# Redistribution of the pre-norm row scaling (the `xn` tiles) between the Scalar and Vector engines in the fused output-projection and norm tail

A Trainium2 kernel in raw Bass, reviewed for correctness before it was run.

## The reference

~~~python
import math
import jax
import jax.numpy as jnp
from jax import lax
import numpy as np
D_MODEL = 1024
BATCH = 1
SEQ = 512
DEPTH = 2
GRID_W = 64
CTX_LEN = 256
ROPE_THETA = 10000.0
Q_BLOCK = 128
EPS = 1e-6
CHUNK = 128
A_GROUPS = 4
A_GROUP_DIM = D_MODEL // 8
D_A = A_GROUPS * A_GROUP_DIM
B_HEADS = 8
B_KV_HEADS = 2
B_HEAD_DIM = 128
EV_A_END = 2 * D_A
EV_Q_END = EV_A_END + B_HEADS * B_HEAD_DIM
EV_K_END = EV_Q_END + B_KV_HEADS * B_HEAD_DIM
EV_IN = EV_K_END + B_KV_HEADS * B_HEAD_DIM
EV_OUT = D_A + B_HEADS * B_HEAD_DIM
D_C = D_MODEL // 2
CONV_W = 31
MLA_HEADS = 8
MLA_NOPE = 128
MLA_ROPE = 64
MLA_V = 128
Q_LORA = D_MODEL // 2
KV_LORA = D_MODEL // 4
OD_C_END = 2 * D_C
OD_Q_END = OD_C_END + Q_LORA
OD_IN = OD_Q_END + KV_LORA + MLA_ROPE
OD_OUT = D_C + MLA_HEADS * MLA_V
D_FF = 2816
FFN_CONV_W = 3
kernel_name = "hybrid_gmlp_gqa_conformer_mla_convffn_dit"
def rmsnorm(x, g):
    xf = x.astype(jnp.float32)
    y = xf * lax.rsqrt(jnp.mean(xf * xf, axis=-1, keepdims=True) + EPS)
    return (y * g.astype(jnp.float32)).astype(x.dtype)
def layernorm(x, g, b):
    xf = x.astype(jnp.float32)
    mu = jnp.mean(xf, axis=-1, keepdims=True)
    xc = xf - mu
    y = xc * lax.rsqrt(jnp.mean(xc * xc, axis=-1, keepdims=True) + EPS)
    return (y * g.astype(jnp.float32) + b.astype(jnp.float32)).astype(x.dtype)
def dwconv(x, w, b):
    k = w.shape[0]
    y = lax.conv_general_dilated(
        x, w[:, None, :].astype(x.dtype), window_strides=(1,),
        padding=[(k // 2, k // 2)], dimension_numbers=('NWC', 'WIO', 'NWC'),
        feature_group_count=x.shape[-1])
    return y + b.astype(x.dtype)
def axial_rope_tables(row, col, d_rot):
    n_freq = d_rot // 4
    freq = ROPE_THETA ** (-jnp.arange(n_freq, dtype=jnp.float32) / n_freq)
    ang = jnp.concatenate([row[:, None] * freq, col[:, None] * freq], axis=-1)
    return jnp.cos(ang), jnp.sin(ang)
def apply_rope(x, cos, sin):
    b, n, h, d = x.shape
    xp = x.reshape(b, n, h, d // 2, 2)
    x0, x1 = xp[..., 0], xp[..., 1]
    cs = cos[None, :, None, :].astype(x.dtype)
    sn = sin[None, :, None, :].astype(x.dtype)
    return jnp.stack([x0 * cs - x1 * sn, x0 * sn + x1 * cs], axis=-1).reshape(b, n, h, d)
def block_attention(q, k, v, scale):
    b, n, g, r, dq = q.shape
    nb = n // Q_BLOCK
    qb = jnp.moveaxis(q.reshape(b, nb, Q_BLOCK, g, r, dq), 1, 0)
    def one_block(q_blk):
        s = jnp.einsum('bqgrd,bkgd->bgrqk', q_blk, k, preferred_element_type=jnp.float32) * scale
        p = jax.nn.softmax(s, axis=-1).astype(v.dtype)
        return jnp.einsum('bgrqk,bkgd->bqgrd', p, v)
    o = lax.map(one_block, qb)
    return jnp.moveaxis(o, 0, 1).reshape(b, n, g * r * v.shape[-1])
def spatial_gating(z, ln_g, ln_b, w_s, b_s):
    z = jax.nn.gelu(z)
    u, v = jnp.split(z, 2, axis=-1)
    v = layernorm(v, ln_g, ln_b)
    b, n, _ = v.shape
    vb = v.reshape(b, n // CHUNK, CHUNK, A_GROUPS, A_GROUP_DIM)
    s = jnp.einsum('gpq,bnqgd->bnpgd', w_s, vb) + b_s.T[:, :, None]
    return u * s.reshape(b, n, D_A)
def conformer_conv(z, conv_w, conv_b, ln_g, ln_b):
    a, gt = jnp.split(z, 2, axis=-1)
    h = dwconv(a * jax.nn.sigmoid(gt), conv_w, conv_b)
    return jax.nn.silu(layernorm(h, ln_g, ln_b))
def mla_q(z_q, g_cq, w_uq, cos, sin):
    b, n, _ = z_q.shape
    q = (rmsnorm(z_q, g_cq) @ w_uq).reshape(b, n, MLA_HEADS, MLA_NOPE + MLA_ROPE)
    if cos is None:
        return q
    return jnp.concatenate([q[..., :MLA_NOPE], apply_rope(q[..., MLA_NOPE:], cos, sin)], axis=-1)
def mla_kv(z_kv, g_ckv, w_ukv, cos, sin):
    b, n, _ = z_kv.shape
    kv = (rmsnorm(z_kv[..., :KV_LORA], g_ckv) @ w_ukv).reshape(b, n, MLA_HEADS, MLA_NOPE + MLA_V)
    k_rope = z_kv[..., KV_LORA:].reshape(b, n, 1, MLA_ROPE)
    if cos is not None:
        k_rope = apply_rope(k_rope, cos, sin)
    k = jnp.concatenate([kv[..., :MLA_NOPE], jnp.broadcast_to(k_rope, (b, n, MLA_HEADS, MLA_ROPE))], axis=-1)
    return k, kv[..., MLA_NOPE:]
def even_mixer(h_lat, h_ctx, w_in, a_ln, w_s, b_s, qk_g, w_out, cos, sin, with_ctx_out):
    b, n, _ = h_lat.shape
    l = h_ctx.shape[1]
    rep = B_HEADS // B_KV_HEADS
    scale = B_HEAD_DIM ** -0.5
    kvw = B_KV_HEADS * B_HEAD_DIM
    zc_kv = h_ctx @ w_in[:, EV_Q_END:]
    k_ctx = rmsnorm(zc_kv[..., :kvw].reshape(b, l, B_KV_HEADS, B_HEAD_DIM), qk_g[1])
    v_ctx = zc_kv[..., kvw:].reshape(b, l, B_KV_HEADS, B_HEAD_DIM)
    z = h_lat @ w_in
    a_lat = spatial_gating(z[..., :EV_A_END], a_ln[0], a_ln[1], w_s, b_s)
    q = apply_rope(rmsnorm(z[..., EV_A_END:EV_Q_END].reshape(b, n, B_HEADS, B_HEAD_DIM), qk_g[0]), cos, sin)
    k = apply_rope(rmsnorm(z[..., EV_Q_END:EV_K_END].reshape(b, n, B_KV_HEADS, B_HEAD_DIM), qk_g[1]), cos, sin)
    v = z[..., EV_K_END:].reshape(b, n, B_KV_HEADS, B_HEAD_DIM)
    att = block_attention(q.reshape(b, n, B_KV_HEADS, rep, B_HEAD_DIM),
                          jnp.concatenate([k_ctx, k], axis=1), jnp.concatenate([v_ctx, v], axis=1), scale)
    o_lat = jnp.concatenate([a_lat, att], axis=-1) @ w_out
    if not with_ctx_out:
        return o_lat, None
    zc = h_ctx @ w_in[:, :EV_Q_END]
    a_ctx = spatial_gating(zc[..., :EV_A_END], a_ln[0], a_ln[1], w_s, b_s)
    q_ctx = rmsnorm(zc[..., EV_A_END:].reshape(b, l, B_HEADS, B_HEAD_DIM), qk_g[0])
    att_ctx = block_attention(q_ctx.reshape(b, l, B_KV_HEADS, rep, B_HEAD_DIM), k_ctx, v_ctx, scale)
    o_ctx = jnp.concatenate([a_ctx, att_ctx], axis=-1) @ w_out
    return o_lat, o_ctx
def odd_mixer(h_lat, h_ctx, w_in, conv_w, conv_b, c_ln, g_cq, g_ckv, w_uq, w_ukv, w_out, cos, sin, with_ctx_out):
    scale = (MLA_NOPE + MLA_ROPE) ** -0.5
    k_ctx, v_ctx = mla_kv(h_ctx @ w_in[:, OD_Q_END:], g_ckv, w_ukv, None, None)
    z = h_lat @ w_in
    c_lat = conformer_conv(z[..., :OD_C_END], conv_w, conv_b, c_ln[0], c_ln[1])
    q = mla_q(z[..., OD_C_END:OD_Q_END], g_cq, w_uq, cos, sin)
    k, v = mla_kv(z[..., OD_Q_END:], g_ckv, w_ukv, cos, sin)
    att = block_attention(q[:, :, :, None, :], jnp.concatenate([k_ctx, k], axis=1),
                          jnp.concatenate([v_ctx, v], axis=1), scale)
    o_lat = jnp.concatenate([c_lat, att], axis=-1) @ w_out
    if not with_ctx_out:
        return o_lat, None
    zc = h_ctx @ w_in[:, :OD_Q_END]
    c_ctx_o = conformer_conv(zc[..., :OD_C_END], conv_w, conv_b, c_ln[0], c_ln[1])
    q_ctx = mla_q(zc[..., OD_C_END:], g_cq, w_uq, None, None)
    att_ctx = block_attention(q_ctx[:, :, :, None, :], k_ctx, v_ctx, scale)
    o_ctx = jnp.concatenate([c_ctx_o, att_ctx], axis=-1) @ w_out
    return o_lat, o_ctx
def conv_ffn(h, w_in, conv_w, conv_b, w_out):
    z = h @ w_in
    g = dwconv(z[..., :D_FF], conv_w, conv_b)
    return (jax.nn.silu(g) * z[..., D_FF:]) @ w_out
def setup_inputs(seed: int = 0) -> dict:
    key = jax.random.key(seed)
    ks = iter(jax.random.split(key, 40))
    ne, no = (DEPTH + 1) // 2, DEPTH // 2
    def nrm(shape, scale):
        return jax.random.normal(next(ks), shape, jnp.float32) * scale
    def gain(shape):
        return 1.0 + nrm(shape, 0.05)
    return dict(
        x=nrm((BATCH, SEQ, D_MODEL), 1.0),
        c=nrm((BATCH, D_MODEL), 1.0),
        ctx=nrm((BATCH, CTX_LEN, D_MODEL), 1.0),
        c_ctx=nrm((D_MODEL,), 1.0),
        mod_w=nrm((DEPTH, D_MODEL, 6 * D_MODEL), 0.5 * D_MODEL ** -0.5),
        mod_b=nrm((DEPTH, 6 * D_MODEL), 0.02),
        norm_g=gain((DEPTH, 4, D_MODEL)),
        ffn_w_in=nrm((DEPTH, D_MODEL, 2 * D_FF), D_MODEL ** -0.5),
        ffn_conv_w=nrm((DEPTH, FFN_CONV_W, D_FF), FFN_CONV_W ** -0.5),
        ffn_conv_b=nrm((DEPTH, D_FF), 0.02),
        ffn_w_out=nrm((DEPTH, D_FF, D_MODEL), D_FF ** -0.5),
        ev_w_in=nrm((ne, D_MODEL, EV_IN), D_MODEL ** -0.5),
        ev_a_ln=jnp.stack([gain((ne, D_A)), nrm((ne, D_A), 0.02)], axis=1),
        ev_w_s=nrm((ne, A_GROUPS, CHUNK, CHUNK), CHUNK ** -0.5),
        ev_b_s=1.0 + nrm((ne, A_GROUPS, CHUNK), 0.1),
        ev_qk_g=gain((ne, 2, B_HEAD_DIM)),
        ev_w_out=nrm((ne, EV_OUT, D_MODEL), EV_OUT ** -0.5),
        od_w_in=nrm((no, D_MODEL, OD_IN), D_MODEL ** -0.5),
        od_conv_w=nrm((no, CONV_W, D_C), CONV_W ** -0.5),
        od_conv_b=nrm((no, D_C), 0.02),
        od_c_ln=jnp.stack([gain((no, D_C)), nrm((no, D_C), 0.02)], axis=1),
        od_g_cq=gain((no, Q_LORA)),
        od_g_ckv=gain((no, KV_LORA)),
        od_w_uq=nrm((no, Q_LORA, MLA_HEADS * (MLA_NOPE + MLA_ROPE)), Q_LORA ** -0.5),
        od_w_ukv=nrm((no, KV_LORA, MLA_HEADS * (MLA_NOPE + MLA_V)), KV_LORA ** -0.5),
        od_w_out=nrm((no, OD_OUT, D_MODEL), OD_OUT ** -0.5),
    )
def reference(x, c, ctx, c_ctx, mod_w, mod_b, norm_g, ffn_w_in, ffn_conv_w, ffn_conv_b, ffn_w_out,
              ev_w_in, ev_a_ln, ev_w_s, ev_b_s, ev_qk_g, ev_w_out,
              od_w_in, od_conv_w, od_conv_b, od_c_ln, od_g_cq, od_g_ckv, od_w_uq, od_w_ukv, od_w_out):
    n = x.shape[1]
    rows = n // GRID_W
    row = jnp.repeat(jnp.arange(rows, dtype=jnp.float32), GRID_W)
    col = jnp.tile(jnp.arange(GRID_W, dtype=jnp.float32), rows)
    cos_b, sin_b = axial_rope_tables(row, col, B_HEAD_DIM)
    cos_d, sin_d = axial_rope_tables(row, col, MLA_ROPE)
    s_c = jax.nn.silu(c)
    s_cc = jax.nn.silu(c_ctx)
    x_lat, x_ctx = x, ctx
    for layer in range(DEPTH):
        more = layer < DEPTH - 1
        m_lat = jnp.split((s_c @ mod_w[layer] + mod_b[layer])[:, None, :], 6, axis=-1)
        m_ctx = jnp.split(s_cc @ mod_w[layer] + mod_b[layer], 6, axis=-1)
        g_pre1, g_post1, g_pre2, g_post2 = norm_g[layer]
        h_lat = rmsnorm(x_lat, g_pre1) * (1 + m_lat[1]) + m_lat[0]
        h_ctx = rmsnorm(x_ctx, g_pre1) * (1 + m_ctx[1]) + m_ctx[0]
        i = layer // 2
        if layer % 2 == 0:
            o_lat, o_ctx = even_mixer(h_lat, h_ctx, ev_w_in[i], ev_a_ln[i], ev_w_s[i], ev_b_s[i],
                                      ev_qk_g[i], ev_w_out[i], cos_b, sin_b, more)
        else:
            o_lat, o_ctx = odd_mixer(h_lat, h_ctx, od_w_in[i], od_conv_w[i], od_conv_b[i], od_c_ln[i],
                                     od_g_cq[i], od_g_ckv[i], od_w_uq[i], od_w_ukv[i], od_w_out[i],
                                     cos_d, sin_d, more)
        x_lat = x_lat + m_lat[2] * rmsnorm(o_lat, g_post1)
        f_lat = conv_ffn(rmsnorm(x_lat, g_pre2) * (1 + m_lat[4]) + m_lat[3],
                         ffn_w_in[layer], ffn_conv_w[layer], ffn_conv_b[layer], ffn_w_out[layer])
        x_lat = x_lat + m_lat[5] * rmsnorm(f_lat, g_post2)
        if more:
            x_ctx = x_ctx + m_ctx[2] * rmsnorm(o_ctx, g_post1)
            f_ctx = conv_ffn(rmsnorm(x_ctx, g_pre2) * (1 + m_ctx[4]) + m_ctx[3],
                             ffn_w_in[layer], ffn_conv_w[layer], ffn_conv_b[layer], ffn_w_out[layer])
            x_ctx = x_ctx + m_ctx[5] * rmsnorm(f_ctx, g_post2)
    return x_lat
_drawn_inputs = setup_inputs
def setup_inputs(seed=0):
    import zlib
    import numpy as np
    out = dict(_drawn_inputs(seed))
    spreads = {}
    factors = {'ffn_conv_b': 7.616,
     'ev_b_s': 2.799,
     'ev_qk_g': 8.0,
     'od_conv_b': 56.976,
     'od_g_cq': 8.0,
     'od_g_ckv': 6.766,
     'od_conv_w': 3.437,
     'od_c_ln': 4.201}
    for name, (base, spread) in spreads.items():
        noise = np.random.default_rng([zlib.crc32(name.encode()), seed]).standard_normal(out[name].shape)
        drawn = base * np.exp(spread * noise) if base else spread * noise
        out[name] = jnp.asarray(drawn.astype(out[name].dtype))
    for name, factor in factors.items():
        out[name] = (out[name] * factor).astype(out[name].dtype)
    return out
~~~

## The kernel before

This version passed the check below.

Parts that the change does not touch are left out, as marked.

~~~python
from contextlib import ExitStack
import numpy as np
import concourse.bass as bass
from concourse import mybir
P = 128
F32 = mybir.dt.float32
F32R = mybir.dt.float32r
ALU = mybir.AluOpType
ACT = mybir.ActivationFunctionType
AX_X = mybir.AxisListType.X
D = 1024
KD = D // P
LAT, CTX = 512, 256
TOK = LAT + CTX
LT, NT = LAT // P, TOK // P
FF = 2816
JF = FF // P
HEADS = 8
SLOT = 2048
EPS = 1e-6
KIB = 1024
N_EVZ, N_OUT, N_FF1, N_FF2, N_ODZ, N_UQ, N_UKV = 10, 6, JF, 12, 8, 3, 2
# ... lines 23 to 33 left out
NSLOT = F21 + N_FF2
MODG = 6 * D // 512
MODT = 4 * MODG
S4W = 68
NGRAN = (2 * MODG - 4) * KD
def build(nc, x, ctx, cvec, wpack, modw, modb, normg, ffcw, rope_ev, rope_od, qkg, aln, wsT, bs,
          odcw, odcln, gcq, gckv, out):
    es = ExitStack()
    with es:
# ... lines 43 to 46 left out
        def sem(name):
            return es.enter_context(nc.semaphore(name))
        R_X, R_HT, R_A = 0, 24 * KIB, 72 * KIB
        R_RAW, R_WH, R_WL, R_MOD, R_GM, R_C = (138 * KIB, 154 * KIB, 170 * KIB, 186 * KIB, 194 * KIB, 202 * KIB)
        X = at("X", R_X, [P, NT, D])
# ... lines 52 to 101 left out
        O = at("O", R_HT + 12 * KIB, [P, NT, D])
# ... lines 103 to 117 left out
        KT = at("KT", R_HT, [P, 2, TOK])
# ... lines 119 to 123 left out
        HALO = 15
        G = at("G", R_A + 24 * KIB, [P, 4, LAT + 2 * HALO])
# ... lines 126 to 132 left out
        KRT = at("KRT", R_A + 63 * KIB, [P, TOK])
        Vod = at("Vod", R_A + 33 * KIB, [P, NT, 1024])
        QTn = at("QTn", R_HT, [P, HEADS, LAT])
        QRT = at("QRT", R_HT + 16 * KIB, [P, 4, LAT])
        KTn = at("KTn", R_HT + 24 * KIB, [P, HEADS, TOK])
        QR = at("QR", R_MOD, [P, LT, 512])
# ... lines 139 to 153 left out
        PS = es.enter_context(nc.psum_tensor("PS", [P, 8, 512], F32))
        MODBANK, SELBANK = 6, 7
# ... lines 156 to 170 left out
        NORMS = {"pre0": NT, "pre1": NT, "pre2": NT, "pre3": LT}
        OUTS = {"evo": (12, NT), "ffo0": (JF, NT), "odo": (12, LT), "ffo1": (JF, LT)}
# ... lines 173 to 276 left out
                .then_inc(m_lo_ready, 1)
        def m_product(pe, q, i=None):
            r, k, more = q % 2, q % KD, (0 if i is None else i)
            pe.wait_ge(m_lo_ready, more * 8 + (q + 1))
            if k == 0:
                pe.wait_ge(m_row_ready, more + (q // KD + 4))
            nc.tensor.matmul(PS[0:S4W, MODBANK, :], s4_wide(k), m_hi[r][:, :], start=k == 0, stop=False)
            nc.tensor.matmul(PS[0:S4W, MODBANK, :], s4_wide(k), m_lo[r][:, :], start=False, stop=k == KD - 1)\
                .then_inc(m_used, 1)
        def m_turn(pe, g, i=None):
            more = 0 if i is None else i
            pe.wait_ge(m_row_ready, more + (g + 1))
            if g > 0:
                pe.wait_ge(m_evac, more + g)
            for j in range(4):
                last = nc.tensor.matmul(PS[:, SELBANK, 2 * j:2 * j + 2], m_row[0:4, j * P:(j + 1) * P], sel[0:4, :],
                                        start=True, stop=True)
            last.then_inc(m_sel_ready, 1)
        def first_bank(g):
            return (MODBANK, 0)[g % 2]
        def m_rows(dve, g, i=None, bank=MODBANK):
            more = 0 if i is None else i
            if g < N_MOD0 // 2:
                dve.wait_ge(w_used, 2 * g + 2)
            else:
                dve.wait_ge(m_used, more * 8 + (g - 3) * KD)
            if g > 0:
                dve.wait_ge(m_sel_ready, more + g)
            nc.vector.tensor_copy(m_row[0:4, :], PS[0:4, bank, :]).then_inc(m_row_ready, 1)
        def m_columns(dve, g, i=None):
            more = 0 if i is None else i
            dve.wait_ge(m_sel_ready, more + (g + 1))
            layer, c0 = g // MODG, 4 * (g % MODG)
            cs = slice(c0, c0 + 4) if i is None else bass.ds(i * 4 + c0, 4)
            nc.vector.tensor_tensor(modc[:, layer, cs, :], PS[:, SELBANK, 0:8].rearrange("p (m s) -> p m s", s=2),
                                    modb_sb[:, layer, cs].unsqueeze(2).to_broadcast([P, 4, 2]), ALU.add).then_inc(m_evac, 1)
        TRB = ((3, 4), (5, 7))
        def pre_bank(k, s):
            return PS[:, TRB[k % 2][s], :]
        def power(pool, st, col, done="rstd", count=1):
            pool.wait_ge(S(st, "mean"), count)
            nc.gpsimd.tensor_tensor(col, col, halfneg[:, 0:col.shape[1]], ALU.pow).then_inc(S(st, done), 1)
        def prenorm_gain(dve, layer, which):
            o = 3 * which
            nc.vector.scalar_tensor_tensor(
                out=prescale[:, :, :], in0=modc[:, layer, (o + 1) * KD:(o + 2) * KD, :], scalar=1.0,
                in1=ng[:, layer, 2 * which, :].unsqueeze(2).to_broadcast([P, KD, 2]), op0=ALU.add, op1=ALU.mult)
        def pre_mean(dve, st, t):
            dve.wait_ge(S(st, "ssq"), since(st, "ssq") + t + 1)
            nc.vector.tensor_scalar(rstd[:, 8 + t:9 + t], ssq[:, 16 + t:17 + t], 1.0 / D, EPS, ALU.mult, ALU.add)\
                .then_inc(S(st, "mean"), 1)
        def pre_xn(dve, st, t):
            dve.wait_ge(S(st, "rstd"), since(st, "rstd") + t + 1)
            nc.vector.tensor_scalar(xn[:, t, :], X[:, t, :], rstd[:, 8 + t:9 + t], None, ALU.mult)\
                .then_inc(S(st, "xn"), 1)
        def prenorm_dve(dve, st, layer, which, tiles):
            o, w = 3 * which, tiles * P
            for k in range(KD):
                dve.wait_ge(S(st, "tr"), since(st, "tr") + k + 1)
                if k >= 2:
                    dve.wait_ge(S(st, "hi"), since(st, "hi") + k - 1)
                    if k % 2:
                        dve.wait_ge(S(st, "lo_odd"), since(st, "lo_odd") + k // 2)
                tmp = pre_tmp[k % 2]
                for s, (a, b) in enumerate(((0, LAT), (LAT, w))[:1 + (w > LAT)]):
                    last = nc.vector.tensor_scalar(tmp[:, a:b], pre_bank(k, s)[:, 0:b - a], prescale[:, k, s:s + 1],
                                                   modc[:, layer, o * KD + k, s:s + 1], ALU.mult, ALU.add)
                last.then_inc(S(st, "aff"), 1)
                if k % 2 == 1:
                    j = k - 1
                    dve.wait_ge(S(st, "hi"), since(st, "hi") + k)
                    nc.vector.tensor_tensor(HTl[:, j, 0:w], pre_tmp[0][:, 0:w], HTh[:, j, 0:w].bitcast(F32),
                                            ALU.subtract).then_inc(S(st, "lo_even"), 1)
                    dve.wait_ge(S(st, "lo_even"), since(st, "lo_even") + k // 2 + 1)
        def prenorm_pool(pool, st, tiles):
            w = tiles * P
            for t in range(tiles):
                pool.wait_ge(S(st, "mean"), since(st, "mean") + t + 1)
                nc.gpsimd.tensor_tensor(rstd[:, 8 + t:9 + t], rstd[:, 8 + t:9 + t], halfneg[:, 0:1], ALU.pow)\
                    .then_inc(S(st, "rstd"), 1)
            for k in range(1, KD, 2):
                pool.wait_ge(S(st, "hi"), since(st, "hi") + k + 1)
                nc.gpsimd.tensor_tensor(HTl[:, k, 0:w], pre_tmp[1][:, 0:w], HTh[:, k, 0:w].bitcast(F32),
                                        ALU.subtract).then_inc(S(st, "lo_odd"), 1)
        def prenorm_squares(act, st, tiles, scratch):
            for t in range(tiles):
                nc.scalar.activation(scratch[:, :], X[:, t, :], ACT.Square, accum_out=ssq[:, 16 + t:17 + t])\
                    .then_inc(S(st, "ssq"), 1)
                act.drain()
        def prenorm_act(act, st, tiles):
            w = tiles * P
            for k in range(KD):
                act.wait_ge(S(st, "aff"), since(st, "aff") + k + 1)
                nc.scalar.activation(HTh[:, k, 0:w], pre_tmp[k % 2][:, 0:w], ACT.Copy).then_inc(S(st, "hi"), 1)
        def pre_transposes(pe, st, k, tiles):
            if k == 0:
                pe.wait_ge(S(st, "xn"), since(st, "xn") + tiles)
            if k >= 2:
                pe.wait_ge(S(st, "aff"), since(st, "aff") + k - 1)
            for t in range(tiles):
                last = nc.tensor.transpose(pre_bank(k, t // LT)[:, t % LT * P:t % LT * P + P],
                                           xn[:, t, k * P:(k + 1) * P], ident[:, :])
            last.then_inc(S(st, "tr"), 1)
        def pre_step(pe, st, step, tiles):
            if step == 0:
                pre_transposes(pe, st, 0, tiles)
                pre_transposes(pe, st, 1, tiles)
            if step < KD:
                if step % 2:
                    pe.wait_ge(S(st, "lo_odd"), since(st, "lo_odd") + step // 2 + 1)
                else:
                    pe.wait_ge(S(st, "lo_even"), since(st, "lo_even") + step // 2 + 1)
                if step + 2 < KD:
                    pre_transposes(pe, st, step + 2, tiles)
        def out_ktiles(kt):
            per = (kt + 3) // 4
            return [(h * per + k // 4, k % 4, h, k) for h in range(2) for k in range(kt)]
        OUTB = (0, 1, 2, 6, 7, 3)
        def out_pe(pe, st, n0, kt, tiles, before=None):
            if before is not None:
                pe.wait_ge(S(before, "evac"), JF - 1)
            for q, (s, j, h, k) in enumerate(out_ktiles(kt)):
                n = n0 + s
                if j == 0:
                    weights(pe, n)
                if 2 <= q < 2 + len(gate_chunks(tiles)):
                    if q == 2 and before is not None:
                        pe.wait_ge(S(before, "evac"), JF)
                    pe.wait_ge(S(st, "diag"), since(st, "diag") + q - 1)
                    nc.tensor.matmul(PS[:, 4 + q % 2, :], ones[:, :], diag[:, :, :].rearrange("p a b -> p (a b)"),
                                     start=True, stop=True).then_inc(S(st, "row"), 1)
                if h == 1 and k == kt - 2:
                    continue
                steps = [(q, j, k, t) for t in range(tiles)]
                if h == 1 and k == kt - 1:
                    steps = sorted([(q - 1, j - 1, k - 1, t) for t in range(tiles)] + steps,
                                   key=lambda x: (x[3] + (3 if x[0] == q else 0), -x[0]))
                waited = set()
                for qq, jj, kk, t in steps:
                    if qq not in waited:
                        pe.wait_ge(S(st, "a_lo"), since(st, "a_lo") + qq + 1)
                        waited.add(qq)
                    if h == 1 and k == 0:
                        pe.wait_ge(S(st, "o_copy"), since(st, "o_copy") + t + 1)
                    if q == 0 and before is not None and OUTB[t] == 7:
                        pe.wait_ge(m_evac, 2 * MODG)
                    if q == 0 and before is not None and OUTB[t] == 3:
                        pe.wait_ge(S(before, "evac"), JF)
                    tc, o = slice(t * P, (t + 1) * P), PS[:, OUTB[t], :]
                    wc = slice(jj * 512, jj * 512 + 512)
                    ah, al = a_hi[qq % 2][:, tc], a_lo[qq % 2][:, tc]
                    nc.tensor.matmul(o, ah, w_hi[n % 2][:, wc], start=kk == 0, stop=False)
                    nc.tensor.matmul(o, ah, w_lo[n % 2][:, wc], start=False, stop=False)
                    last = nc.tensor.matmul(o, al, w_hi[n % 2][:, wc], start=False, stop=kk == kt - 1)
                    if kk == kt - 1:
                        last.then_inc(S(st, "acc"), 1)
                if k == kt - 1:
                    pe.drain().then_inc(S(st, "a_used"), 1 + h)
                else:
                    last.then_inc(S(st, "a_used"), 1)
                if j == 3 or k == kt - 1:
                    pe.drain().then_inc(w_used, 1)
        def part_hi(act, st, q, kt, tiles, A):
            k = q % kt
            nc.scalar.activation(a_hi[q % 2][:, 0:tiles * P], A[:, k, :], ACT.Copy).then_inc(S(st, "a_hi"), 1)
        def part_lo(dve, st, q, kt, tiles, A):
            dve.wait_ge(S(st, "a_hi"), since(st, "a_hi") + q + 1)
            nc.vector.tensor_tensor(a_lo[q % 2][:, 0:tiles * P], A[:, q % kt, :], a_hi[q % 2][:, 0:tiles * P].bitcast(F32),
                                    ALU.subtract).then_inc(S(st, "a_lo"), 1)
        def out_act(act, st, n0, kt, tiles, A, n_next, before=None):
            def square(h, t):
                act.wait_ge(S(st, "acc"), since(st, "acc") + h * tiles + t + 1)
                nc.scalar.activation(junk2[:, (t % 2) * 512:(t % 2) * 512 + 512], PS[:, OUTB[t], :], ACT.Square,
                                     accum_out=ssq[:, 2 * t + h:2 * t + h + 1]).then_inc(S(st, "ssq"), 1)
                if t % 2:
                    act.drain()
            for q, (s, j, h, k) in enumerate(out_ktiles(kt)):
                if q >= 2:
                    act.wait_ge(S(st, "a_used"), since(st, "a_used") + q - 1)
                if q >= 2 or before is None:
                    if before is not None and q == 2:
                        act.wait_ge(S(before, "evac"), JF)
                    part_hi(act, st, q, kt, tiles, A)
                if h == 1 and k == 0:
                    for t in range(tiles):
                        square(0, t)
                if j == 1:
                    if s + 1 < 2 * ((kt + 3) // 4):
                        round_hi(act, n0 + s + 1)
                    elif n_next is not None:
                        round_hi(act, n_next)
            return lambda t: square(1, t)
        def out_then_norm_act(act, square, st, sp, tiles):
            for t in range(tiles + 3):
                if t < tiles:
                    square(t)
                if t >= 3:
                    act.wait_ge(S(st, "x"), since(st, "x") + t - 2)
                    nc.scalar.activation(junk3[:, :], X[:, t - 3, :], ACT.Square, accum_out=ssq[:, 13 + t:14 + t])\
                        .then_inc(S(sp, "ssq"), 1)
                if 5 <= t < tiles + 3:
                    act.wait_ge(S(sp, "rstd"), since(sp, "rstd") + t - 4)
                    nc.scalar.activation(xn[:, t - 5, :], X[:, t - 5, :], ACT.Copy, scale=rstd[:, 3 + t:4 + t])\
                        .then_inc(S(sp, "xn"), 1)
                act.drain()
        def out_dve(dve, st, n0, kt, tiles, A, layer, which, n_next, before=None):
            gate = 3 * which + 2
            nc.vector.tensor_tensor(gmcol[:, :, :], modc[:, layer, gate * KD:(gate + 1) * KD, :],
                                    ng[:, layer, 2 * which + 1, :].unsqueeze(2).to_broadcast([P, KD, 2]), ALU.mult)
            chunks = gate_chunks(tiles)
            def gate_row(c):
                if 1 <= c <= len(chunks):
                    s, half = chunks[c - 1]
                    dve.wait_ge(S(st, "row"), since(st, "row") + c)
                    nc.vector.tensor_copy(gmB[:, s, half * 512:half * 512 + 512], PS[:, 4 + (c - 1) % 2, :])
                if 0 <= c < len(chunks):
                    s, half = chunks[c]
                    dve.drain()
                    nc.vector.tensor_tensor(
                        diag[:, :, :], ident[:, :].unsqueeze(1).to_broadcast([P, 4, P]),
                        gmcol[:, 4 * half:4 * half + 4, s:s + 1].to_broadcast([P, 4, P]), ALU.mult)\
                        .then_inc(S(st, "diag"), 1)
            def gated(h, t):
                dve.wait_ge(S(st, "ssq"), since(st, "ssq") + h * tiles + t + 1)
                cols = slice(h * 512, h * 512 + 512)
                nc.vector.tensor_tensor(O[:, t, cols], PS[:, OUTB[t], :], gmB[:, 0 if t < LT else 1, cols], ALU.mult)\
                    .then_inc(S(st, "o_copy"), 1)
                if h == 1:
                    nc.vector.tensor_scalar(rstd[:, t:t + 1], ssq[:, 2 * t + 1:2 * t + 2], ssq[:, 2 * t:2 * t + 1],
                                            1.0 / D, ALU.add, ALU.mult).then_inc(S(st, "mean"), 1)
            for q, (s, j, h, k) in enumerate(out_ktiles(kt)):
                gate_row(q - 2)
                if q >= 2 or before is None:
                    part_lo(dve, st, q, kt, tiles, A)
                if h == 1 and k == 0:
                    for t in range(tiles):
                        gated(0, t)
                    part = ssq[:, 0:2 * tiles].rearrange("p (t h) -> p t h", h=2)[:, :, 0]
                    nc.vector.tensor_scalar(part, part, EPS * D, None, ALU.add)
                    dve.drain()
                if j == 1:
                    if s + 1 < 2 * ((kt + 3) // 4):
                        take_lo(dve, n0 + s + 1)
                    elif n_next is not None:
                        take_lo(dve, n_next)
            if which == 0:
                prenorm_gain(dve, layer, 1)
            elif layer == 0:
                prenorm_gain(dve, 1, 0)
            dve.drain()
            def tail(t):
                if t < tiles:
                    gated(1, t)
                if 2 <= t < tiles + 2:
                    t -= 2
                    dve.wait_ge(S(st, "rstd"), since(st, "rstd") + t + 1)
                    nc.vector.scalar_tensor_tensor(out=X[:, t, :], in0=O[:, t, :], scalar=rstd[:, t:t + 1],
                                                   in1=X[:, t, :], op0=ALU.mult, op1=ALU.add).then_inc(S(st, "x"), 1)
            return tail
        def out_pool(pool, st, tiles):
            for t in range(tiles):
                pool.wait_ge(S(st, "mean"), since(st, "mean") + t + 1)
                nc.gpsimd.tensor_tensor(rstd[:, t:t + 1], rstd[:, t:t + 1], halfneg[:, 0:1], ALU.pow)\
                    .then_inc(S(st, "rstd"), 1)
        def out_then_norm_dve(dve, tail, sp, layer, which, tiles):
            for t in range(tiles + 4):
                tail(t)
                if t >= 4:
                    pre_mean(dve, sp, t - 4)
            for t in range(tiles - 2, tiles):
                pre_xn(dve, sp, t)
            prenorm_dve(dve, sp, layer, which, tiles)
        def ffn_grans(ns, q0, i=None):
            if q0 is None or ns == 0 or (isinstance(i, int) and ns + 2 * i >= 20):
                return []
            return list(range(q0, q0 + 8)) if ns == 1 else list(range(q0 + 8 + 4 * (ns - 2), q0 + 8 + 4 * (ns - 2) + 4))
        def ffn_pe(pe, st, n0, tok, q0, g0, norm):
            def slot(ns, i=None):
                n = n0 + ns
                weights(pe, n, i)
                if ns >= 2:
                    pe.wait_ge(S(st, "evac"), (0 if i is None else i * 2) + (ns - 1))
                grans = ffn_grans(ns, q0, i)
                places = (3, 4, 7, 8, 11, 12, 14, 15) if ns == 1 else (5, 7, 11, 13)
                def between(step):
                    if ns == 0:
                        pre_step(pe, norm, step, tok // P)
                    if grans and step in places:
                        m_product(pe, grans[places.index(step)], i)
                    if q0 is not None and step == 10 and ns == 2:
                        m_turn(pe, g0, i)
                feature_slot(ns, n, tok, between).then_inc(w_used, 1)
            slot(0)
            slot(1)
            with pe.Fori(0, JF // 2 - 2) as i:
                slot(2, i)
                slot(3, i)
            slot(2, JF // 2 - 2)
            slot(3, JF // 2 - 2)
        def ffn_act(act, st, layer, n0, tok, q0, after):
            def slot(u, i, last=False):
                y, b = yb[u % 2], 3 * (u % 2)
                u2 = u % 2
                round_hi(act, n0 + u + 1, i=i)
                for q in ffn_grans(u, q0, i)[2:]:
                    m_round(act, q, i)
                ii = 0 if i is None else i
                act.wait_ge(S(st, "tap"), ii * 2 + (u + 1))
                act.wait_ge(w_used, ii * 2 + (n0 + u + 1))
                if last:
                    after()
                nc.scalar.activation(y[:, 0:LAT], PS[:, b, :], ACT.Identity, bias=cws[u2][:, 3:4], scale=cws[u2][:, 1:2])
                if tok > LAT:
                    nc.scalar.activation(y[:, LAT:TOK], PS[:, b + 2, 0:256], ACT.Identity, bias=cws[u2][:, 3:4],
                                         scale=cws[u2][:, 1:2])
                act.drain().then_inc(S(st, "mid"), 1)
                for q in ffn_grans(u + 1, q0, i)[:2]:
                    m_round(act, q, i)
                act.wait_ge(S(st, "conv"), ii * 2 + (u + 1))
                nc.scalar.activation(y[:, 0:tok], y[:, 0:tok], ACT.Silu).then_inc(S(st, "silu"), 1)
            slot(0, None)
            slot(1, None)
            with act.Fori(0, JF // 2 - 3) as i:
                slot(2, i)
                slot(3, i)
            for i in (JF // 2 - 3, JF // 2 - 2):
                slot(2, i)
                slot(3, i, i == JF // 2 - 2)
        def ffn_dve(dve, st, layer, n0, tok, A, q0, g0, after):
            def slot(u, i, last_slot=False):
                y, b, u2 = yb[u % 2], 3 * (u % 2), u % 2
                ii = 0 if i is None else i
                take_lo(dve, n0 + u + 1, i)
                for q in ffn_grans(u, q0, i)[2:]:
                    m_split(dve, q, i)
                if q0 is not None and u == 2:
                    m_columns(dve, g0, i)
                nc.vector.tensor_copy(cws[u2][:, :], cw[:, layer, bass.ds(ii * 2 + u, 1), :].rearrange("p a b -> p (a b)"))\
                    .then_inc(S(st, "tap"), 1)
                if last_slot:
                    after()
                dve.wait_ge(S(st, "mid"), ii * 2 + (u + 1))
                streams = ((0, LAT, PS[:, b, :]),) + (((LAT, TOK, PS[:, b + 2, 0:256]),) if tok > LAT else ())
                for w, dst, src in ((0, 1, 0), (2, 0, 1)):
                    for a, e, g in streams:
                        n = e - a - 1
                        last = nc.vector.scalar_tensor_tensor(
                            out=y[:, a + dst:a + dst + n], in0=g[:, src:src + n], scalar=cws[u2][:, w:w + 1],
                            in1=y[:, a + dst:a + dst + n], op0=ALU.mult, op1=ALU.add)
                    if w == 0:
                        dve.drain()
                last.then_inc(S(st, "conv"), 1)
                if u in (1, 3) and ffn_grans(u, q0, i):
                    m_rows(dve, g0 + u // 2, i)
                for q in ffn_grans(u + 1, q0, i)[:2]:
                    m_split(dve, q, i)
                dve.wait_ge(S(st, "silu"), ii * 2 + (u + 1))
                parts = ((0, LAT, PS[:, b + 1, :]),) + (((LAT, TOK, PS[:, b + 2, 256:512]),) if tok > LAT else ())
                for a, e, z in parts:
                    last = nc.vector.tensor_tensor(
                        A[:, bass.ds(ii * 2 + u, 1), a:e].rearrange("p a b -> p (a b)"), y[:, a:e], z, ALU.mult)
                last.then_inc(S(st, "evac"), 1)
            slot(0, None)
            slot(1, None)
            with dve.Fori(0, JF // 2 - 3) as i:
                slot(2, i)
                slot(3, i)
            for i in (JF // 2 - 3, JF // 2 - 2):
                slot(2, i)
                slot(3, i, i == JF // 2 - 2)
        def units(odd):
            lat = [(h, t, NT, 0) for h in range(HEADS) for t in range(LT)]
            return lat if odd else lat + [(h, t, 2, LT) for h in range(HEADS) for t in range(LT, NT)]
        def attn_pe(pe, st, odd, extra=lambda u: None):
            U = units(odd)
            PT, Pb, V = (PTo, Pod, Vod) if odd else (PTe, Pe, Vev)
            def q_transpose(u):
                h, t, nk, k0 = U[u]
                if u >= 1:
                    pe.wait_ge(S(st, "qT"), u)
                nc.tensor.transpose(PS[:, 6, 0:P], Zq[:, t, h * P:(h + 1) * P], ident[:, :]).then_inc(S(st, "qtr"), 1)
            def scores(u):
                h, t, nk, k0 = U[u]
                if not odd:
                    pe.wait_ge(S(st, "qT"), u + 1)
                if u >= 2:
                    pe.wait_ge(S(st, "exp"), u - 1)
                for a, e in (((0, 512), (512, 768)) if nk == NT else ((0, 256),)):
                    ks = slice(k0 * P + a, k0 * P + e)
                    o = PS[:, 2 * (u % 2) + a // 512, 0:e - a]
                    if odd:
                        qs = slice(t * P, (t + 1) * P)
                        r = slice(64 * (h % 2), 64 * (h % 2) + 64)
                        nc.tensor.matmul(o, QTn[:, h, qs], KTn[:, h, ks], start=True, stop=False)
                        last = nc.tensor.matmul(o, QRT[r, h // 2, qs], KRT[r, ks], start=False, stop=True)
                    else:
                        last = nc.tensor.matmul(o, qTe[u % 2][:, :], KT[:, h // 4, ks], start=True, stop=True)
                last.then_inc(S(st, "s"), 1)
            for u in range(2):
                if not odd:
                    q_transpose(u)
                scores(u)
            if not odd:
                q_transpose(2)
            for u, (h, t, nk, k0) in enumerate(U):
                pe.wait_ge(S(st, "p"), u + 1)
                if u >= 1:
                    pe.wait_ge(S(st, "pT"), u)
                for j in range(nk):
                    last = nc.tensor.transpose(ps2(4, TOK)[:, j * P:(j + 1) * P], Pb[u % len(Pb)][:, j * P:(j + 1) * P],
                                               ident[:, :])
                last.then_inc(S(st, "ptr"), 1)
                if u + 2 < len(U):
                    scores(u + 2)
                if u + 3 < len(U) and not odd:
                    q_transpose(u + 3)
                pe.wait_ge(S(st, "pT"), u + 1)
                if u >= 1:
                    pe.wait_ge(S(st, "ocopy"), u)
                for j in range(nk):
                    c = h * P if odd else (h // 4) * P
                    last = nc.tensor.matmul(PS[:, 7, 0:P], V[:, k0 + j, c:c + P], PT[u % 2][:, j * P:(j + 1) * P],
                                            start=j == 0, stop=j == nk - 1)
                last.then_inc(S(st, "o"), 1)
                extra(u)
        def attn_act(act, st, odd, scale, extra=lambda u: None):
            U = units(odd)
            PT, Pb = (PTo, Pod) if odd else (PTe, Pe)
            def q_copy(u):
                act.wait_ge(S(st, "qtr"), u + 1)
                if u >= 2:
                    act.wait_ge(S(st, "s"), u - 1)
                nc.scalar.activation(qTe[u % 2][:, :], PS[:, 6, 0:P], ACT.Copy).then_inc(S(st, "qT"), 1)
            def exps(u):
                nk = U[u][2]
                if u >= len(Pb):
                    act.wait_ge(S(st, "ptr"), u - len(Pb) + 1)
                act.wait_ge(S(st, "max"), u + 1)
                nc.scalar.activation(Pb[u % len(Pb)][:, 0:nk * P], ps2(2 * (u % 2), nk * P), ACT.Exp,
                                     bias=rmax[:, u % 2:u % 2 + 1], scale=scale,
                                     accum_out=rsum[:, u % 2:u % 2 + 1]).then_inc(S(st, "exp"), 1)
            if not odd:
                for u in range(3):
                    q_copy(u)
            exps(0)
            for u, (h, t, nk, k0) in enumerate(U):
                if u + 1 < len(U):
                    exps(u + 1)
                act.wait_ge(S(st, "ptr"), u + 1)
                if u >= 2:
                    act.wait_ge(S(st, "o"), u - 1)
                nc.scalar.activation(PT[u % 2][:, 0:nk * P], ps2(4, nk * P), ACT.Copy).then_inc(S(st, "pT"), 1)
                if u + 3 < len(U) and not odd:
                    q_copy(u + 3)
                extra(u)
        def attn_dve(dve, st, odd, scale, cat, extra):
            U = units(odd)
            Pb = Pod if odd else Pe
            def maxima(u):
                dve.wait_ge(S(st, "s"), u + 1)
                if u >= 2:
                    dve.wait_ge(S(st, "exp"), u - 1)
                m = rmax[:, u % 2:u % 2 + 1]
                nc.vector.reduce_max(m, ps2(2 * (u % 2), U[u][2] * P), AX_X)
                dve.drain()
                nc.vector.tensor_scalar(m, m, -scale, None, ALU.mult).then_inc(S(st, "max"), 1)
            def normalise(u):
                dve.wait_ge(S(st, "exp"), u + 1)
                sm, pr = rsum[:, u % 2:u % 2 + 1], Pb[u % len(Pb)][:, 0:U[u][2] * P]
                nc.vector.reciprocal(sm, sm)
                dve.drain()
                nc.vector.tensor_scalar(pr, pr, sm, None, ALU.mult).then_inc(S(st, "p"), 1)
# ... lines 749 to 769 left out
        CLN = 25
        QK_SLOTS = (0, 2, 3, 4, 5)
# ... lines 772 to 1177 left out
        def _(dve):
# ... lines 1179 to 1199 left out
            for t in range(NT + 1):
                if t < NT:
                    pre_mean(dve, "pre0", t)
                if t:
                    pre_xn(dve, "pre0", t - 1)
            take_lo(dve, EV0)
            prenorm_dve(dve, "pre0", 0, 0, NT)
# ... lines 1207 to 1468 left out
def _rope(d_rot):
# ... lines 1470 to 1472 left out
    col = np.tile(np.arange(64, dtype=np.float32), LAT // 64)
# ... lines 1474 to 1476 left out
def kernel(x, c, ctx, c_ctx, mod_w, mod_b, norm_g, ffn_w_in, ffn_conv_w, ffn_conv_b, ffn_w_out,
# ... lines 1478 to 1523 left out
    args = [nc.dram_tensor(k, v.shape, mybir.dt.from_np(v.dtype), kind="ExternalInput").ap() for k, v in arrays.items()]
    args.append(nc.dram_tensor("out", (LAT, D), F32, kind="ExternalOutput").ap())
# ... lines 1526 to 1529 left out
~~~

## The change

After each output projection but the last (`ffo1`) the kernel scales the residual rows by their reciprocal RMS into `xn`, and the Tensor engine then transposes `xn` for the next matmul. The change rebalances that scaling. The Scalar engine keeps only the first two tiles, in the shadow of its squares, and the Vector engine takes the later tiles once its own tail has drained. The aim is to shorten the Scalar engine's serial chain at the end of the stage and start the next prenorm sooner.

~~~diff
--- before.py
+++ after.py
@@ -473,9 +473,9 @@
                 if t >= 3:
                     act.wait_ge(S(st, "x"), since(st, "x") + t - 2)
                     nc.scalar.activation(junk3[:, :], X[:, t - 3, :], ACT.Square, accum_out=ssq[:, 13 + t:14 + t])\
                         .then_inc(S(sp, "ssq"), 1)
-                if 5 <= t < tiles + 3:
+                if 5 <= t < 7:
                     act.wait_ge(S(sp, "rstd"), since(sp, "rstd") + t - 4)
                     nc.scalar.activation(xn[:, t - 5, :], X[:, t - 5, :], ACT.Copy, scale=rstd[:, 3 + t:4 + t])\
                         .then_inc(S(sp, "xn"), 1)
                 act.drain()
@@ -542,10 +542,12 @@
             for t in range(tiles + 4):
                 tail(t)
                 if t >= 4:
                     pre_mean(dve, sp, t - 4)
-            for t in range(tiles - 2, tiles):
+            for t in range(5, tiles):
                 pre_xn(dve, sp, t)
+                if t >= tiles + 1:
+                    pre_xn(dve, sp, t - tiles + 1)
             prenorm_dve(dve, sp, layer, which, tiles)
         def ffn_grans(ns, q0, i=None):
             if q0 is None or ns == 0 or (isinstance(i, int) and ns + 2 * i >= 20):
                 return []
~~~

## The check

The check is the build for the chip, then a run in the instruction-level simulator with its race detector on. The run must end, and the outputs must be finite and agree with the reference within bounds. The ways it can end:

A. it passes
B. a data race: two accesses to the same memory (SBUF, PSUM or DRAM) that nothing orders, a PSUM bank conflict among them
C. a semaphore race: a wait that different increments can meet, or an increment or clear that is not ordered with a wait and can change what the wait sees
D. deadlock or hang: instructions wait on each other for ever, whether the build finds the cycle, the simulator stops, or the run times out
E. NaN or inf turns up in an output or on the way
F. wrong values: finite, but they differ from the reference by more than the check allows
G. a read of memory that was never written or still holds another tile's data, or an access out of bounds
H. the build refuses the kernel: no space, an operand or instruction that the hardware rules do not allow, or a check of the builder such as low-precision accumulation
I. the chip stops the program with an error

## The review, before the run

The edit touches one producer set, the writes of `xn[:, t, :]`, and one semaphore, `S(sp, "xn")`. The consumer is `pre_transposes`, which at `k == 0` executes `pe.wait_ge(S(st, "xn"), since(st, "xn") + tiles)`. The stage must therefore deliver exactly one increment per tile.

**Count before the change.** The Scalar engine ran `5 <= t < tiles + 3` inside `range(tiles + 3)`.
- For `tiles = 6` that is t = 5..8, so tiles 0..3.
- For `tiles = 4` it is t = 5, 6, so tiles 0 and 1.

The Vector engine ran `range(tiles - 2, tiles)`, which gives tiles 4, 5 or tiles 2, 3. The totals were 6 and 4, both exact.

**Count after the change, Scalar engine.** `5 <= t < 7` gives t = 5 and 6, which is tiles 0 and 1, for either value of `tiles`. That is two increments.

**Count after the change, Vector engine.** The loop is `for t in range(5, tiles)`.
- For `tiles = 6` it has one trip, t = 5, and runs `pre_xn(dve, sp, 5)`.
- The inner test `if t >= tiles + 1` needs t >= 7. The loop bound keeps t below `tiles`, so the test is never true and its `pre_xn` is dead code.
- For `tiles = 4` the range is empty.

**Totals.** With six tiles there are 2 + 1 = 3 increments against a wait for 6, and tiles 2, 3 and 4 of `xn` have no writer. With four tiles there are 2 increments against a wait for 4.

**Can another increment fill the gap?** In the visible code `xn` is raised only in `pre_xn` and in `out_then_norm_act`. `pre0` has its own loop, which calls `pre_xn` for all NT tiles. If the stages share one semaphore, `since(st, "xn")` adds the earlier stages' totals to the threshold, so `pre0`'s six are already spent. `prenorm_pool` raises only `rstd` and `lo_odd`.

**What then waits on what.** At `pre1`, the first norm reached through this tail, the Tensor engine stops in `pre_step(..., 0, ...)` before its first transpose, so `tr` never rises. The Vector engine enters `prenorm_dve` and waits on `tr`. The Scalar engine waits on `aff` in `prenorm_act`. The Pool engine waits on `hi` before its first `lo_odd`. No engine can supply the missing `xn` increments, so the run cannot end.

**Could something else fail first?**
- Race on `xn`: the Scalar engine writes tiles 0 and 1 and the Vector engine writes tile 5, which are disjoint. Each write waits on its own `rstd` count (`since + t - 4` and `since + t + 1`). No race is found.
- Read of X in `pre_xn(5)`: the chain is `x`, `ssq`, `mean`, `rstd`, each step with a semaphore. It is unchanged.
- Read of `xn` tiles 2..4, unwritten in this stage: this would be a stale or uninitialised read, but the Tensor engine's wait stands in front of it and is never met.
- `ssq` and `rstd` columns: `13 + t` and `3 + t` still map to 16 + tile and 8 + tile. They are unchanged.
- `mean` and `rstd` counts: `pre_mean` still runs for t - 4 = 0..tiles-1, and Pool matches it.
- PSUM: the banks in `TRB` and `OUTB` are untouched.
- Build: operands and shapes are unchanged, so a refusal is unlikely. A static check for unsatisfiable waits would still count as a hang.
- Numerics: no wrong value can reach `out`, because the first layer's FFN never starts.

The place that deserves the least trust is the Vector loop `for t in range(5, tiles)` with its unreachable `t >= tiles + 1` branch. Its bounds look written for a loop running to about `tiles + 4`.

Chances: A 1%, B 1%, C 1%, D 94%, E 0%, F 1%, G 1%, H 1%, I 0%.

Forecast: D

## The result

The version deadlocked.

~~~text
DeadlockException: Deadlock detected!
simulate(): machine quiescent with 54 timeline(s) still parked — deadlock:
  core 0 I-12067: parked on SemWait { wait: SyncWait { sync_type: semaphore, id: 199, ant_name: Some("pre_tr"), wait_mode: sem_ge_imm, wait_value: Some(9), wait_reg: None }, receive_overhead_ns: 7 }
  core 0 I-12068: parked on DeviceAcquire { device: Engine { engine: DVE, component: WAIT_STAGE }, role: OTHER, parts: DeviceParts { mask: 65535, mode: 0 } }
  core 0 I-12070: parked on DeviceAcquire { device: Engine { engine: DVE, component: WAIT_STAGE }, role: OTHER, parts: DeviceParts { mask: 65535, mode: 0 } }
  core 0 I-12071: parked on DeviceAcquire { device: Engine { engine: DVE, component: WAIT_STAGE }, role: OTHER, parts: DeviceParts { mask: 65535, mode: 0 } }
  core 0 I-12073: parked on DeviceAcquire { device: Engine { engine: DVE, component: WAIT_STAGE }, role: OTHER, parts: DeviceParts { mask: 65535, mode: 0 } }
  core 0 I-12076: parked on DeviceAcquire { device: Engine { engine: DVE, component: WAIT_STAGE }, role: OTHER, parts: DeviceParts { mask: 65535, mode: 0 } }
  core 0 I-1788: parked on SemWait { wait: SyncWait { sync_type: semaphore, id: 151, ant_name: Some("pre_aff"), wait_mode: sem_ge_imm, wait_value: Some(9), wait_reg: None }, receive_overhead_ns: 8 }
  core 0 I-1790: parked on DeviceAcquire { device: Engine { engine: Activation, component: WAIT_STAGE }, role: OTHER, parts: DeviceParts { mask: 65535, mode: 0 } }
  core 0 I-1792: parked on DeviceAcquire { device: Engine { engine: Activation, component: WAIT_STAGE }, role: OTHER, parts: DeviceParts { mask: 65535, mode: 0 } }
  core 0 I-1794: parked on DeviceAcquire { device: Engine { engine: Activation, component: WAIT_STAGE }, role: OTHER, parts: DeviceParts { mask: 65535, mode: 0 } }
  core 0 I-1796: parked on DeviceAcquire { device: Engine { engine: Activation, component: WAIT_STAGE }, role: OTHER, parts: DeviceParts { mask: 65535, mode: 0 } }
  core 0 I-1798: parked on DeviceAcquire { device: Engine { engine: Activation, component: WAIT_STAGE }, role: OTHER, parts: DeviceParts { mask: 65535, mode: 0 } }
  core 0 I-1800: parked on DeviceAcquire { device: Engine { engine: Activation, component: WAIT_STAGE }, role: OTHER, parts: DeviceParts { mask: 65535, mode: 0 } }
  core 0 I-1802: parked on DeviceAcquire { device: Engine { engine: Activation, component: WAIT_STAGE }, role: OTHER, parts: DeviceParts { mask: 65535, mode: 0 } }
  core 0 I-1805: parked on DeviceAcquire { device: Engine { engine: Activation, component: WAIT_STAGE }, role: OTHER, parts: DeviceParts { mask: 65535, mode: 0 } }
[cut]
~~~

## The repair

A later version passed the same check. Against the failing version:

~~~diff
--- before.py
+++ after.py
@@ -537,22 +537,21 @@
             for t in range(tiles):
                 pool.wait_ge(S(st, "mean"), since(st, "mean") + t + 1)
                 nc.gpsimd.tensor_tensor(rstd[:, t:t + 1], rstd[:, t:t + 1], halfneg[:, 0:1], ALU.pow)\
                     .then_inc(S(st, "rstd"), 1)
         def out_then_norm_dve(dve, tail, sp, layer, which, tiles):
             for t in range(tiles + 4):
                 tail(t)
                 if t >= 4:
                     pre_mean(dve, sp, t - 4)
-            for t in range(5, tiles):
-                pre_xn(dve, sp, t)
-                if t >= tiles + 1:
-                    pre_xn(dve, sp, t - tiles + 1)
+                if t >= 7:
+                    pre_xn(dve, sp, t - 5)
+            pre_xn(dve, sp, tiles - 1)
             prenorm_dve(dve, sp, layer, which, tiles)
         def ffn_grans(ns, q0, i=None):
             if q0 is None or ns == 0 or (isinstance(i, int) and ns + 2 * i >= 20):
                 return []
             return list(range(q0, q0 + 8)) if ns == 1 else list(range(q0 + 8 + 4 * (ns - 2), q0 + 8 + 4 * (ns - 2) + 4))
         def ffn_pe(pe, st, n0, tok, q0, g0, norm):
             def slot(ns, i=None):
                 n = n0 + ns
                 weights(pe, n, i)
~~~

## Why

**The fault.** The Tensor engine starts each prenorm only after one `xn` increment per tile: `pe.wait_ge(S(st, "xn"), since(st, "xn") + tiles)` in `pre_transposes` at `k == 0`. The change splits the writes of `xn` so that some tiles have no writer.

On the Scalar engine `if 5 <= t < 7:` admits t = 5 and 6. With `xn[:, t - 5, :]` these are tiles 0 and 1, so two increments.

On the Vector engine `for t in range(5, tiles):` has one trip for six tiles, t = 5, and it scales tile 5. The inner test `if t >= tiles + 1:` needs t of at least 7, while t stays below 6, so its `pre_xn` never runs. That makes three increments for six tiles, and tiles 2, 3 and 4 are never scaled. For four tiles the range is empty, so two increments would meet a wait for four.

**How the message comes about.** The Vector engine is parked on `pre_tr` with value 9. In `prenorm_dve` the threshold is `since(st, "tr") + k + 1`, with k from 0 to 7. One earlier norm of eight transpose groups gives a base of 8, so 9 is k = 0 of the second norm. By the order of `NORMS` that is `pre1`, which has `NT` = 6 tiles.

In code order the Vector engine passes its tail, all of `pre_mean` and `pre_xn(dve, sp, 5)` before that wait. It has therefore already given every `xn` increment it has for this norm.

The Scalar engine is parked on `pre_aff` with value 9, the k = 0 wait of `prenorm_act`. The Vector engine raises `aff` only after its `tr` wait.

In the printed code `tr` is raised only at the end of `pre_transposes`, after the `xn` wait at k = 0. If the base for `xn` is the six of `pre0`, that wait asks for 12 and the total stops at 9. The chain is Scalar on Vector, Vector on Tensor, and Tensor on increments that no instruction will make. The root is a missing producer, not a wrong order of waits.

**The repair.** It leaves the Scalar bound `5 <= t < 7` as it is. It replaces the short Vector loop with `if t >= 7:` and `pre_xn(dve, sp, t - 5)` inside `for t in range(tiles + 4):`, followed by `pre_xn(dve, sp, tiles - 1)`.
- Six tiles: t = 7, 8, 9 give tiles 2, 3, 4, and the last call gives tile 5. With the Scalar engine's two, that is six.
- Four tiles: only t = 7 qualifies and gives tile 2, and the last call gives tile 3. With the Scalar engine's two, that is four.

Each `pre_xn` of tile t - 5 comes one trip after the `pre_mean` of that tile, so its `rstd` wait can be met. This cures the fault: every tile is written once and the count is exact. No wait was weakened, and all three added lines of the repair belong to the cure.

**Not settled.** The tool's list is cut, so the Tensor engine's own wait and the Pool engine's are not printed. `since`, the semaphore table and the call sites of the tail are in lines left out. The totals 9 and 12 are counted from the code, not read from a run. The four-tile case was not reached by the failing run.

## On a chip

The fault would most likely hang a chip too, because the `xn` wait needs three increments more than the instructions ahead of the blocked waits make, and any later increments stand behind those waits. This rests on the code and on the Trainium skill's "Debugging Trainium Hangs", which names unsatisfiable semaphore waits as a cause of kernel-level hangs; a chip run was not run.

## The review in hindsight

The forecast was right, and the cause it named is the one the repair removes. The deciding step was evaluating the bounds for both values of `tiles`: "With six tiles there are 2 + 1 = 3 increments against a wait for 6". It also showed that `t >= tiles + 1` cannot hold inside `range(5, tiles)`.

The predicted positions match what was printed: the Vector engine waits on `tr` and the Scalar engine on `aff`, both with the value of the first step of the second norm. The statements about the Tensor and Pool engines agree with the code, but the cut list does not confirm them.

The review also rightly put the unwritten `xn` tiles behind the unmet wait. That is why the hang comes before any stale or uninitialised read.

## What to carry to other kernels

When the trips of a per-tile job are divided anew between two engines, list the tiles each one takes for every tile count in use, and check that the union is each tile exactly once. Then compare the sum of increments with the consumer's wait. Test every inner condition against its loop's bounds: a branch that the bounds make unreachable may be the missing producer. In a deadlock dump, use the wait values to find the stage and step, and follow the chain back to a semaphore that falls short although every producer ahead of the parked instructions has finished.
